# A change to a kernel

A Trainium2 kernel in raw Bass. Each change is traced through the code before it is run; then its result is given, and at the end why.

## The inputs

From the reference program:

~~~python
D_MODEL = 1024
BATCH = 1
SEQ = 256
DEPTH = 1
D_MIX = D_MODEL
ATT_HEADS = 8
ATT_KV_HEADS = 2
ATT_HEAD_DIM = D_MIX // 16
ATT_WIDTH = ATT_HEADS * ATT_HEAD_DIM
ATT_KV_WIDTH = ATT_KV_HEADS * ATT_HEAD_DIM
WINDOW = 128
MLSTM_HEADS = 4
MLSTM_WIDTH = D_MIX - ATT_WIDTH
MLSTM_HEAD_DIM = MLSTM_WIDTH // MLSTM_HEADS
MLSTM_CHUNK = 64
QK_CONV_WIDTH = 4
IN_COLS = ATT_WIDTH + 2 * ATT_KV_WIDTH + 4 * MLSTM_WIDTH + 2 * MLSTM_HEADS
X_HEADS = 4
X_HEAD_DIM = D_MODEL // X_HEADS
MEM_LEN = 256
D_FF = 2816
FFN_CONV_WIDTH = 3
RMS_EPS = 1e-6
NEG_BIG = -1e30
DEPTH_2 = 2
CHUNK = 64
N_A = max(1, DEPTH_2 // 2)
N_B = DEPTH_2 - N_A
GDN_HEADS = 8
GDN_HEAD_DIM = 128
GDN_WIDTH = GDN_HEADS * GDN_HEAD_DIM
CONV_WIDTH = 4
SB_HEADS = 16
SB_HEAD_DIM = 64
SB_WIDTH = SB_HEADS * SB_HEAD_DIM
Q_BLOCK = 128
EPS = 1e-6
_drawn_inputs = setup_inputs
def setup_inputs(seed=0):
    out = dict(first_inputs(seed))
    for name, value in second_inputs(seed + 1).items():
        if name != "x":
            out[name + "_2"] = value
    return out
def setup_inputs(seed=0):
    import zlib
    import numpy as np
    out = dict(_drawn_inputs(seed))
    spreads = {}
    factors = {'norm_mix_g': 6.434,
     'conv_qk_b': 8.0,
     'attn_sinks': 4.001,
     'norm_xattn_g': 8.0,
     'norm_mem_g': 8.0,
     'norm_ffn_g': 3.789,
     'conv_ffn_b': 5.439,
     'norm_final_g': 2.83,
     'norm_g_2': 8.0,
     'b_ada_2': 2.899,
     'a_log_a_2': 3.215,
     'o_gain_a_2': 8.0,
     'kv_norm_g_2': 8.0,
     'b_ada_kv_2': 8.0,
     'k_gain_2': 8.0,
     'q_gain_b_2': 8.0}
    for name, (base, spread) in spreads.items():
        noise = np.random.default_rng([zlib.crc32(name.encode()), seed]).standard_normal(out[name].shape)
        drawn = base * np.exp(spread * noise) if base else spread * noise
        out[name] = jnp.asarray(drawn.astype(out[name].dtype))
    for name, factor in factors.items():
        out[name] = (out[name] * factor).astype(out[name].dtype)
    return out
~~~

## The kernel

This version passes the check below. Parts that the changes do not touch are left out, as marked.

~~~python
from contextlib import ExitStack
import numpy as np
import concourse.bass as bass
from concourse import mybir
F32 = mybir.dt.float32
F32R = mybir.dt.float32r
ALU = mybir.AluOpType
ACT = mybir.ActivationFunctionType
AX = mybir.AxisListType.X
P = 128
T = 256
KC = 8
D = 1024
DFF = 2816
FC = DFF // P
EPS = 1e-6
BIG = 1e30
NRAW = 5
NHL = 3
AHEAD = 2
NTR = 6
RATE_G = 1
LNEXP = "natural_log_exp_and_others"
VEC = {}
CON = {}
def _place(table, names):
    at = 0
    for name, n in names:
        table[name] = (at, n)
        at += n
    return at
NVEC = _place(VEC, [
    ("g_mix", 8), ("g_x", 8), ("g_mem", 8), ("g_ffn", 8), ("g_fin", 8), ("g_a", 8), ("g_b", 8), ("g_kv", 8),
    ("b_ada0", 24), ("b_ada1", 24), ("b_kv", 16), ("cqk_w", 32), ("cqk_b", 8), ("cff_w", 66), ("cff_b", 22),
    ("ca_w", 96), ("o_gain", 1), ("k_gain", 1), ("q_gain", 1), ("c", 8), ("sink", 8),
    ("bi", 1), ("bf", 1), ("alog", 1), ("dt", 1)])
NCON = _place(CON, [
    ("ident", 128), ("ones", 128), ("blk", 128), ("ntri", 128), ("nones", 128),
    ("dist", 256), ("mlev", 7 * 128), ("biases", 8)])
CONR = {}
NCONR = _place(CONR, [("ident", 128), ("strict", 128), ("incl", 128)])
def constants():
    c = np.zeros((P, NCON), np.float32)
    i = np.arange(P)[:, None]
    j = np.arange(P)[None, :]
    def put(name, a):
        at, n = CON[name]
        c[:a.shape[0], at:at + a.shape[1]] = a
    put("ident", (i == j).astype(np.float32))
    put("ones", np.ones((P, P)))
    put("blk", (i // 64 == j // 64).astype(np.float32))
    put("ntri", -(i >= j).astype(np.float32))
    put("nones", -np.ones((P, P)))
    far = 1e34
    k = np.arange(256)[None, :]
    dist = i + 128 - k
    put("dist", np.where((dist >= 0) & (dist < 128), dist, far))
    lev = []
    for s in (1, 2, 4, 8, 16, 32, 64):
        lev.append(((i // (2 * s) == j // (2 * s)) & (i % (2 * s) < s) & (j % (2 * s) >= s)).astype(np.float32))
    put("mlev", np.concatenate(lev, 1))
    b = np.zeros((P, 8), np.float32)
    b[:, 0] = EPS
    b[:, 1] = 128 * EPS
    b[:, 2] = 64 * EPS
    b[:, 3] = 1.0
    put("biases", b)
    r = np.concatenate([i == j, np.where(i >= j, -BIG, 0.0), np.where(i > j, -BIG, 0.0)], 1)
    return c, r.astype(np.float32)
def columns(name):
    if name == "aq":
        return np.concatenate([np.r_[j * 64:j * 64 + 64, (j + 4) * 64:(j + 4) * 64 + 64] for j in range(4)])
    return None
def plan():
    u = []
    def add(name, first, n=1, kc=8, w=256):
        for i in range(first, first + n):
            u.append((name, i, kc, w))
    add("aq", 0, 2)
    add("akv", 0)
    add("mqk", 0, 4)
    add("mv", 0, 2)
    add("mo", 0, 2)
    add("xk", 0, 4)
    add("xv", 0, 4)
    add("wout", 0, 4)
    add("xq", 0, 4)
    add("xo", 0, 4)
    for i in range(22):
        add("up", i)
        if i % 2:
            add("ada0", i // 2)
    add("ada0", 11)
    add("down", 0, 16, 11, 128)
    ada = [("adakv", i) for i in range(8)] + [("ada1", i) for i in range(12)]
    for i in range(4):
        for part in range(3):
            add("qkva", 4 * part + i)
            add(*ada.pop(0))
    for i in range(4):
        add("za", i)
        add(*ada.pop(0))
    for a in ada:
        add(*a)
    add("outa", 0, 4)
    add("sbk", 0, 4)
    add("sbv", 0, 4)
    add("sbq", 0, 4)
    add("sbz", 0, 4)
    add("outb", 0, 4)
    return u
def unit_layout(w, kc, width):
    rows, cols = w.shape
    if kc == 8:
        a = w.reshape(8, P, cols // width, width)
        return a.transpose(2, 1, 0, 3).reshape(-1, P * kc * width)
    a = w.reshape(2, kc, P, cols // width, width)
    return a.transpose(3, 0, 2, 1, 4).reshape(-1, P * kc * width)
class Queue:
    def __init__(self, sem):
        self.sem = sem
        self.items = []
        self.count = 0
    def put(self, fn, waits=(), sig=True):
        self.items.append((fn, list(waits), sig))
        if sig:
            self.count += 1
        return (self.sem, self.count)
    def mark(self):
        fn, waits, sig = self.items[-1]
        assert sig is False
        self.items[-1] = (fn, waits, True)
        self.count += 1
        return (self.sem, self.count)
    def emit(self, eng):
        seen = {}
        for fn, waits, sig in self.items:
            need = {}
            for s, v in waits:
                need[s.name] = (s, max(v, need.get(s.name, (s, 0))[1]))
            for name, (s, v) in need.items():
                if seen.get(name, 0) < v:
                    eng.wait_ge(s, v)
                    seen[name] = v
            ins = fn(eng)
            if sig is True:
                ins.then_inc(self.sem, 1)
class Ring:
    def __init__(self, bufs):
        self.bufs = bufs
        self.free = [(i, []) for i in range(len(bufs))]
    def take(self):
        i, free = self.free.pop(0)
        return i, self.bufs[i], free
    def give(self, i, *evs):
        self.free.append((i, list(evs)))
def program(nc, xT, memT, vec, con, conr, wg1, wg2, wst, wsd, outT):
    ctx = ExitStack()
    with ctx:
        def sb(name, shape, dt=F32, c=ctx):
            return c.enter_context(nc.sbuf_tensor(name, shape, dt))
        def sem(name):
            return ctx.enter_context(nc.semaphore(name))
        PE, AC, DV, PO, SP = (Queue(sem(n)) for n in ("s_pe", "s_act", "s_dve", "s_pool", "s_sp"))
        psb = [ctx.enter_context(nc.psum_tensor(f"ps{i}", [P, 512], F32)) for i in range(8)]
        PS = Ring([b[:, :] for b in psb[:7]])
        modps = psb[7]
        raw = [sb(f"raw{i}", [P, 2048]) for i in range(NRAW)]
        whi = [sb(f"whi{i}", [P, 2048], F32R) for i in range(NHL)]
        wlo = [sb(f"wlo{i}", [P, 2048], F32R) for i in range(NHL)]
        s_raw = [sem(f"s_raw{i}") for i in range(NRAW)]
        cst = sb("cst", [P, NCON])
        crt = sb("crt", [P, NCONR], F32R)
        vc = sb("vc", [P, NVEC])
        x = sb("x", [P, KC, T])
        tmp = sb("tmp", [P, KC, T])
        p0hi = sb("p0hi", [P, KC, T], F32R)
        p0lo = sb("p0lo", [P, KC, T], F32R)
        g1 = sb("g1", [P, KC, 8])
        g2 = sb("g2", [P, KC, 16])
        cact = sb("cact", [P, 8])
        mod = sb("mod", [P, 64])
        R0, R1, R2 = (sb(f"rows{i}", [8, 512]) for i in range(3))
        cols = sb("cols", [P, 64])
        sm = sb("sm", [P, 64])
        TR = Ring([sb(f"tr{i}", [P, 512])[:, :] for i in range(NTR)])
        rs_t = sb("rs", [P, T])
        acc = sb("acc", [P, T])
        def V(name, i=0, n=1, p=P):
            at = VEC[name][0]
            return vc[0:p, at + i:at + i + n]
        def C(name, a=0, b=None, p=P):
            at, n = CON[name]
            b = n if b is None else b
            return cst[0:p, at + a:at + b]
        def CR(name):
            at, n = CONR[name]
            return crt[:, at:at + n]
        ident, ones = C("ident"), C("ones")
        def flat(a):
            return a.rearrange("p a b -> p (a b)")
        def rep(a, n):
            return a.unsqueeze(1).broadcast_to([a.shape[0], n, a.shape[1]])
        def mm(out, lhsT, rhs, start, stop, w=(), sig=False, skip=False):
            return PE.put(lambda e: e.matmul(out, lhsT, rhs, start=start, stop=stop, skip_group_check=skip), w, sig)
        def tp(out, in_, idn, w=(), sig=False):
            return PE.put(lambda e: e.transpose(out, in_, idn), w, sig)
        def act(out, in_, f, w=(), bias=None, scale=None, accum=None):
            kw = {}
            if bias is not None:
                kw["bias"] = bias
            if scale is not None:
                kw["scale"] = scale
            if accum is not None:
                kw["accum_out"] = accum
            return AC.put(lambda e: e.activation(out, in_, f, **kw), w)
        def tt(out, a, b, op, w=(), q=None):
            return (q or DV).put(lambda e: e.tensor_tensor(out, a, b, op), w)
        def ts(out, a, s1, s2, op0, op1=None, w=(), q=None):
            if op1 is None:
                return (q or DV).put(lambda e: e.tensor_scalar(out, a, s1, None, op0), w)
            return (q or DV).put(lambda e: e.tensor_scalar(out, a, s1, s2, op0, op1), w)
        def stt(out, a, s, b, op0, op1, w=()):
            return DV.put(lambda e: e.scalar_tensor_tensor(out=out, in0=a, scalar=s, in1=b, op0=op0, op1=op1), w)
        def cp(out, a, w=(), q=None):
            if q is AC:
                return act(out, a, ACT.Copy, w)
            return (q or DV).put(lambda e: e.tensor_copy(out, a), w)
        def recip(out, a, w=()):
            return DV.put(lambda e: e.reciprocal(out, a), w)
        def rmax(out, a, w=()):
            return DV.put(lambda e: e.reduce_max(out, a, AX), w)
        def scan(out, a, b, op0, op1, w=()):
            return DV.put(lambda e: e.tensor_tensor_scan(out, a, b, 0.0, op0, op1), w)
        def quiet(q, fn, w=()):
            q.put(fn, w, "quiet")
            q.count -= 1
        def table():
            quiet(AC, lambda e: e.preload_act_table_set(LNEXP))
        def fence():
            return [(q.sem, q.count) for q in (PE, AC, DV, PO)]
        s_in = {n: sem("s_in_" + n) for n in ("x", "mem", "vec", "con", "conr", "g")}
        def load(name, dst, src):
            quiet(AC, lambda e: e.dma_start(dst, src).then_inc(s_in[name], 16))
        load("x", x[:, :, :], xT)
        load("vec", vc[:, :], vec)
        load("con", cst[:, :], con)
        L = {n: (s_in[n], 16) for n in s_in}
        L["g"] = (s_in["g"], 32)
        units = plan()
        src_at = []
        na = nb = 0
        for name, i, kc, w in units:
            if kc == 8:
                src_at.append(wst[na])
                na += 1
            else:
                src_at.append(wsd[nb])
                nb += 1
        st = {"load": 0, "prep": 0, "unit": 0, "part": 0, "hl": 0}
        rawfree = {}
        hl_of = {}
        hl_done = [[] for _ in range(NHL)]
        done = {}
        oper = {}
        handler = {}
        cur = {}
        def load_units():
            while st["load"] < len(units) and (st["load"] < NRAW or st["load"] - NRAW in rawfree):
                k = st["load"]
                st["load"] += 1
                kc, w = units[k][2], units[k][3]
                dst, src, s = raw[k % NRAW][:, 0:kc * w], src_at[k], s_raw[k % NRAW]
                quiet(SP, lambda e, dst=dst, src=src, s=s: e.dma_start(dst, src).then_inc(s, 16),
                      rawfree.get(k - NRAW, ()))
        def arrived(k):
            return (s_raw[k % NRAW], 16 * (k // NRAW + 1))
        def is_ada(k):
            return units[k][0].startswith("ada")
        def prep_unit():
            k = st["prep"]
            st["prep"] += 1
            if is_ada(k):
                return
            n = units[k][2] * units[k][3]
            i = st["hl"] % NHL
            st["hl"] += 1
            r = raw[k % NRAW][:, 0:n]
            e1 = act(whi[i][:, 0:n], r, ACT.Copy, [arrived(k)] + hl_done[i])
            e2 = tt(wlo[i][:, 0:n], r, whi[i][:, 0:n].bitcast(F32), ALU.subtract, [e1] + hl_done[i])
            hl_of[k] = (i, e1, e2)
            rawfree[k] = [e1, e2]
            hl_done[i] = None
            load_units()
        def products(bank, wh, wl, hi, lo, c, form, w, k0, first, last, ws):
            ev = None
            for m in range(max(1, w // P) if form == "B" else 2):
                out = bank[:, m * T:(m + 1) * T] if form == "B" else bank[:, m * w:(m + 1) * w]
                for n, (wx, ax) in enumerate(((wh, hi), (wh, lo), (wl, hi))):
                    if form == "B":
                        a, b = wx[:, c, m * P:(m + 1) * P], ax[:, k0 + c, :]
                    else:
                        a, b = ax[:, k0 + c, m * P:(m + 1) * P], wx[:, c, :]
                    end = m == (w // P if form == "B" else 2) - 1 and n == 2
                    ev = mm(out, a, b, first and m == 0 and n == 0, last and end, ws, sig=last and end,
                            skip=True)
                    ws = ()
            return ev
        def step():
            k = st["unit"]
            name, i, kc, w = units[k]
            if st["part"] == 0:
                while st["prep"] <= min(k + AHEAD, len(units) - 1):
                    prep_unit()
            if is_ada(k):
                r = raw[k % NRAW][:, :].rearrange("p (k w) -> p k w", k=KC)
                col = {"ada0": 0, "ada1": 24, "adakv": 48}[name] + 2 * i
                ws = [arrived(k), e_cact] + mod_read
                for m in range(2):
                    for c in range(KC):
                        ev = mm(modps[:, col + m:col + m + 1], r[:, c, m * P:(m + 1) * P], cact[:, c:c + 1],
                                c == 0, c == KC - 1, ws, sig=(c == KC - 1 and m == 1))
                        ws = ()
                rawfree[k] = [ev]
                load_units()
                done[name, i] = ev
                st["unit"] += 1
                return
            hi, lo, ready, form = oper[name]
            n, e1, e2 = hl_of[k]
            wh = whi[n][:, 0:kc * w].rearrange("p (k w) -> p k w", k=kc)
            wl = wlo[n][:, 0:kc * w].rearrange("p (k w) -> p k w", k=kc)
            k0 = 0
            more = False
            if kc != 8:
                k0 = kc * (i % 2)
                more = i % 2 == 0
            if st["part"] == 0:
                if k0 == 0:
                    cur["r"], cur["bank"], cur["free"] = PS.take()
                else:
                    cur["free"] = []
            ws = list(cur["free"]) + [e1, e2]
            parts = 4
            per = -(-kc // parts)
            c0 = st["part"] * per
            for c in range(c0, min(c0 + per, kc)):
                first, last = c == 0 and k0 == 0, c == kc - 1 and not more
                if form == "AB":
                    b_ = cur["bank"]
                    for j, f in enumerate("BA"):
                        for m in range(1 if f == "B" else 2):
                            for q, (wx, ax) in enumerate(((wh, hi), (wh, lo), (wl, hi))):
                                if f == "B":
                                    o_, a, b = b_[:, 0:T], wx[:, c, 0:P], ax[:, c, :]
                                else:
                                    o_ = b_[:, T + m * P:T + (m + 1) * P]
                                    a, b = ax[:, c, m * P:(m + 1) * P], wx[:, c, P:2 * P]
                                end = last and f == "A" and m == 1 and q == 2
                                ev = mm(o_, a, b, c == 0 and f == "B" and q == 0, end, ws + ready[c], sig=end,
                                        skip=True)
                                ws = []
                else:
                    ev = products(cur["bank"], wh, wl, hi, lo, c, form, w, k0, first, last, ws + ready[k0 + c])
                ws = []
            st["part"] += 1
            if st["part"] == parts:
                if more:
                    ev = PE.mark()
                hl_done[n] = [ev]
                st["part"] = 0
                st["unit"] += 1
                if not more:
                    done[name, i] = ev
                    handler[name](i, cur["r"], cur["bank"], ev)
        def at(name, i=0):
            return next(k for k, u in enumerate(units) if u[0] == name and u[1] == i)
        def run_to(k):
            while st["unit"] < k:
                step()
        def blend(gens, width, limit, rate=1):
            gens, active, parked = list(gens), [], []
            while gens or active or parked:
                while gens and len(active) < width:
                    active.append(gens.pop(0))
                for g in list(parked):
                    if next(g, "end") == "end":
                        parked.remove(g)
                for g in list(active):
                    said = next(g, "end")
                    if said is not None:
                        active.remove(g)
                        if said == "park":
                            parked.append(g)
                for _ in range(rate):
                    if st["unit"] < limit:
                        step()
        accst = {"free": []}
        def square_pair(i, src, evs):
            t, s, free = TR.take()
            a = act(s, flat(src[:, 2 * i:2 * i + 2, :]), ACT.Square, list(evs) + free)
            if i == 0:
                d = tt(acc[:, :], s[:, 0:T], s[:, T:2 * T], ALU.add, [a] + accst["free"])
            else:
                d = tt(s[:, 0:T], s[:, 0:T], s[:, T:2 * T], ALU.add, [a])
                d = tt(acc[:, :], acc[:, :], s[:, 0:T], ALU.add, [d, accst["d"]])
            accst["d"] = d
            TR.give(t, d)
        def rstd():
            r, bank, free = PS.take()
            ev = mm(bank[:, 0:T], ones, acc[:, :], True, True, [accst["d"], L["con"]] + free, sig=True)
            accst["free"] = [ev]
            table()
            a1 = act(rs_t[:, :], bank[:, 0:T], ACT.Ln, [ev, L["con"]] + accst.get("rs", []),
                     bias=C("biases", 0, 1), scale=1.0 / D)
            a2 = act(rs_t[:, :], rs_t[:, :], ACT.Exp, [a1], scale=-0.5)
            PS.give(r, a1)
            return a2
        def split(hi, lo, src, w):
            a = act(hi, src, ACT.Copy, w)
            d = tt(lo, src, hi.bitcast(F32), ALU.subtract, [a] + list(w))
            return [a, d]
        def apply_gain(e, src, gname, hi, lo, war, ready, twar=()):
            for i in range(4):
                s = slice(2 * i, 2 * i + 2)
                for c in (2 * i, 2 * i + 1):
                    d = stt(tmp[:, c, :], src[:, c, :], V(gname, c), rs_t[:, :], ALU.mult, ALU.mult,
                            [e, L["vec"]] + list(twar))
                ready[2 * i][:] = split(flat(hi[:, s, :]), flat(lo[:, s, :]), flat(tmp[:, s, :]), [d] + list(war))
                ready[2 * i + 1][:] = ready[2 * i]
            accst["rs"] = [d]
        def apply_mod(e, src, A, B, hi, lo, war, ready, evm, keep=None, twar=()):
            keep = tmp if keep is None else keep
            for i in range(4):
                s = slice(2 * i, 2 * i + 2)
                d = tt(keep[:, s, :], src[:, s, :], rep(rs_t[:, :], 2), ALU.mult, [e] + list(twar))
                for c in (2 * i, 2 * i + 1):
                    a = act(keep[:, c, :], keep[:, c, :], ACT.Identity, [d, evm], scale=A(c), bias=B(c))
                ready[2 * i][:] = split(flat(hi[:, s, :]), flat(lo[:, s, :]), flat(keep[:, s, :]), [a] + list(war))
                ready[2 * i + 1][:] = ready[2 * i]
            accst["rs"] = [d]
        def fresh(n=8):
            return [[] for _ in range(n)]
        def conv(bank, wname, war, chunk, taps, ev, outs, bias=None):
            for m, out in enumerate(outs):
                e = act(out, bank[:, m * T:(m + 1) * T], ACT.Identity, [ev, L["vec"]] + list(war),
                        scale=V(wname, (chunk + m) * taps + taps - 1),
                        bias=(0.0 if bias is None else V(bias, chunk + m)))
            es = []
            for m, out in enumerate(outs):
                d = e
                for s in range(1, taps):
                    d = stt(out[:, s:T], bank[:, m * T:(m + 1) * T - s], V(wname, (chunk + m) * taps + taps - 1 - s),
                            out[:, s:T], ALU.mult, ALU.add, [d])
                es.append(d)
            return es
        def residual(gate=None, square=True):
            def f(i, r, bank, ev):
                if gate is None:
                    dst = flat(x[:, 2 * i:2 * i + 2, :])
                    d = tt(dst, bank, dst, ALU.add, [ev])
                else:
                    for m in range(2):
                        c = 2 * i + m
                        d = stt(x[:, c, :], bank[:, m * T:(m + 1) * T], gate(c), x[:, c, :],
                                ALU.mult, ALU.add, [ev])
                PS.give(r, d)
                if square:
                    square_pair(i, x, [d])
            return f
        def exhaust(g):
            for _ in g:
                pass
        e_cact = act(cact[:, :], V("c", 0, 8), ACT.Silu, [L["vec"]])
        mod_read = []
        rp0 = fresh()
        rp1 = fresh()
        sm_free = {}
        ph = ExitStack()
        m_x = sb("m_x", [P, KC, T], c=ph)
        p1hi = sb("p1hi", [P, KC, T], F32R, ph)
        p1lo = sb("p1lo", [P, KC, T], F32R, ph)
        xk = sb("xk", [P, KC, T], c=ph)
        pa = ExitStack()
        aqT = sb("aqT", [P, 4, T], c=pa)
        akT = sb("akT", [P, T], c=pa)
        av = sb("av", [P, 2, P], c=pa)
        mqk = sb("mqk", [P, 8, T], c=pa)
        mv = sb("mv", [P, 2, 512], c=pa)
        smo = sb("smo", [P, 4, T], c=pa)
        crf = flat(smo[:, :, :])[:, 0:NCONR]
        load("conr", crf, conr)
        load("g", g1[:, :, :], wg1)
        load("g", g2[:, :, :], wg2)
        load("mem", m_x[:, :, :], memT)
        load_units()
        for i in range(4):
            square_pair(i, x, [L["x"]])
        e = rstd()
        apply_gain(e, x, "g_mix", p0hi, p0lo, [], rp0)
        e_cr = cp(crt[:, :], crf, [L["conr"]])
        h1_all = list(rp0[7])
        ev_ = {}
        def h_aq(i, r, bank, ev):
            ev_["aq"] = act(flat(aqT[:, 2 * i:2 * i + 2, :]), bank, ACT.Copy, [ev], scale=0.125)
            PS.give(r, ev_["aq"])
        def h_akv(i, r, bank, ev):
            ev_["ak"] = cp(akT[:, :], bank[:, 0:T], [ev], AC)
            ev_["av"] = cp(flat(av[:, :, :]), bank[:, T:2 * T], [ev, ev_["ak"]], DV)
            PS.give(r, ev_["av"])
        def h_mqk(i, r, bank, ev):
            es = conv(bank, "cqk_w", [], 2 * i, 4, ev, [mqk[:, 2 * i + m, :] for m in range(2)], "cqk_b")
            PS.give(r, *es)
            v = flat(mqk[:, 2 * i:2 * i + 2, :])
            ev_["mqk"] = act(v, v, ACT.Silu, es)
        def h_mv(i, r, bank, ev):
            ev_["mv"] = cp(mv[:, :, i * 256:(i + 1) * 256], bank.rearrange("p (t w) -> p t w", t=2), [ev], DV)
            PS.give(r, ev_["mv"])
        def h_mo(i, r, bank, ev):
            ev_["smo"] = act(flat(smo[:, 2 * i:2 * i + 2, :]), bank, ACT.Sigmoid, [ev, e_cr])
            PS.give(r, ev_["smo"])
        xvv = flat(m_x[:, :, :]).rearrange("p (t w) -> p t w", t=2)
        def h_xk(i, r, bank, ev):
            ev_["xk"] = cp(flat(xk[:, 2 * i:2 * i + 2, :]), bank, [ev], AC)
            PS.give(r, ev_["xk"])
        def h_xv(i, r, bank, ev):
            ev_["xv"] = cp(xvv[:, :, i * 256:(i + 1) * 256], bank.rearrange("p (t w) -> p t w", t=2), [ev] + mem_done)
            PS.give(r, ev_["xv"])
# ... lines 529 to 537 left out
        def mlstm_gates():
# ... lines 539 to 548 left out
            e = act(R0[0:4, 0:T], R0[0:4, 0:T], ACT.Ln, [e], bias=C("biases", 3, 4, p=4))
            d = ts(R0[0:4, T:2 * T], gb[0:4, T:2 * T], V("bf", p=4), 0.0, ALU.add, ALU.min, [evg, e])
            d = tt(R0[0:4, T:2 * T], R0[0:4, T:2 * T], R0[0:4, 0:T], ALU.subtract, [d, e])
            dB = scan(R1[0:4, 0:T], C("ones", 0, 1, p=4).broadcast_to([4, T]), R0[0:4, T:2 * T], ALU.mult, ALU.add, [d])
# ... lines 553 to 564 left out
        def mem_norm():
            for i in range(4):
                square_pair(i, m_x, [L["mem"]])
            yield
            e = rstd()
            yield
            apply_gain(e, m_x, "g_mem", p1hi, p1lo, [], rp1, [ev_["tmpfree"]])
            mem_done.extend([accst["rs"][0]])
        slopes = [2.0 ** (-(h + 1)) for h in range(8)]
        def window(j):
            heads = []
            for hh in (j, j + 4):
# ... lines 577 to 595 left out
                x3 = act(sm[:, o + 6:o + 8], nm, ACT.Exp, [en], bias=V("sink", hh))
                heads.append((hh, base, o, t, s2, [x1, x2, x3]))
            yield
            for hh, base, o, t, s2, xs in heads:
# ... lines 600 to 606 left out
            for hh, base, o, t, s2, xs in heads:
                r, bank, free = PS.take()
                for b in range(3):
                    ev = tp(bank[:, b * P:(b + 1) * P], s2[:, b * P:(b + 1) * P], ident,
                            sm_free[o] + free if b == 0 else (), sig=(b == 2))
                TR.give(t, ev)
                t2, pt, sfree = TR.take()
                ec = cp(pt[:, 0:384], bank[:, 0:384], [ev] + sfree, AC)
                PS.give(r, ec)
                pts.append((base, t2, pt, ec))
            yield
            ro, ob, free = PS.take()
# ... lines 619 to 626 left out
            PS.give(ro, ec)
            while ("mo", 1) not in done:
                yield "park"
            rp0[j][:] = split(p0hi[:, j, :], p0lo[:, j, :], aqT[:, j, :], [ec, done["mo", 1]])
# ... lines 631 to 681 left out
        def h_xq(i, r, bank, ev):
            ev_["xq"] = act(flat(xq[:, 2 * i:2 * i + 2, :]), bank, ACT.Copy, [ev] + pa_fence, scale=0.0625)
            PS.give(r, ev_["xq"])
# ... lines 685 to 687 left out
        def cross(h):
            while ("xq", h) not in done:
                yield
            pts = []
            for b in range(2):
# ... lines 693 to 705 left out
                sm_free[o] = [e5]
                pts.append((t, s2, e5))
            yield
            yield
# ... lines 710 to 729 left out
            PS.give(r, ec)
            while ("xq", 3) not in done:
                yield "park"
            xo_in[2 * h][:] = split(flat(p0hi[:, 2 * h:2 * h + 2, :]), flat(p0lo[:, 2 * h:2 * h + 2, :]), dst,
# ... lines 734 to 749 left out
        def h_up(c, r, bank, ev):
            t, g, sfree = TR.take()
            es = conv(bank, "cff_w", sfree, c, 3, ev, [g[:, 0:T]], "cff_b")
            e = act(g[:, 0:T], g[:, 0:T], ACT.Silu, es)
            d = tt(g[:, T:2 * T], g[:, 0:T], bank[:, T:2 * T], ALU.mult, [e])
            PS.give(r, d)
            zr[c][:] = split(zhi[:, c, :], zlo[:, c, :], g[:, T:2 * T], [d] + pb_fence)
            TR.give(t, *zr[c])
        def h_down(i, r, bank, ev):
            c = i // 2
            ev_["x"] = d = tt(x[:, c, :], bank[:, 0:T], x[:, c, :], ALU.add, [ev])
            PS.give(r, d)
            if c % 2:
                square_pair(c // 2, x, [d])
# ... lines 764 to 771 left out
        m0 = tt(mod[:, 0:24], modps[:, 0:24], V("b_ada0", 0, 24), ALU.add, [done["ada0", 11]])
        mod_read.append(m0)
        m1 = stt(mod[:, 8:16], mod[:, 8:16], 1.0, V("g_a", 0, 8), ALU.add, ALU.mult, [m0])
        for c in range(KC):
# ... lines 776 to 795 left out
        def h_qkva(u, r, bank, ev):
            if u < 8:
                dst = qT if u < 4 else kT
                i = u % 4
                es = conv(bank, "ca_w", pf_fence, 2 * u, 4, ev, [dst[:, 2 * i + m, :] for m in range(2)])
                PS.give(r, *es)
                dv = flat(dst[:, 2 * i:2 * i + 2, :])
                silu_ev[u] = act(dv, dv, ACT.Silu, es)
            else:
                t, vt, sfree = TR.take()
                es = conv(bank, "ca_w", sfree, 2 * u, 4, ev, [vt[:, m * T:(m + 1) * T] for m in range(2)])
# ... lines 807 to 809 left out
        def h_za(i, r, bank, ev):
            ev_["sz"] = act(flat(sz[:, 2 * i:2 * i + 2, :]), bank, ACT.Silu, [ev] + pf_fence)
            PS.give(r, ev_["sz"])
        handler["qkva"], handler["za"] = h_qkva, h_za
        G = {}
        def gdn_gates():
# ... lines 816 to 830 left out
            e = act(R0[:, :], R0[:, :], ACT.Ln, [e], bias=C("biases", 3, 4, p=8))
            d1 = ts(R1[:, 0:T], b_, 0.0, None, ALU.min, w=[evg, e] + pb_fence)
            d1 = tt(R1[:, 0:T], R1[:, 0:T], R0[:, 0:T], ALU.subtract, [d1, e])
            d2 = ts(R1[:, T:2 * T], a_, V("dt", p=8), 0.0, ALU.add, ALU.max, [evg])
# ... lines 835 to 858 left out
        def gdn(i):
            Am, Lm, Tm, Um, Xm = work[i % 2]
            hs = (2 * i, 2 * i + 1)
            while ("qkva", 8 + i) not in done or "c3" not in G:
                yield
            table()
            for n, dst in enumerate((qT, kT)):
# ... lines 866 to 869 left out
                ev = mm(bank, ones, sq, True, True, [e1] + free, sig=True)
                e2 = act(sq, bank, ACT.Ln, [ev], scale=(1.0 if n else 128.0), bias=C("biases", 1 - n, 2 - n))
                PS.give(r, e2)
                e3 = act(sq, sq, ACT.Exp, [e2], scale=-0.5)
# ... lines 874 to 888 left out
            for n, h in enumerate(hs):
# ... lines 890 to 900 left out
                PS.give(r, e)
                es.append((t, et, e))
            yield
            r, bank, free = PS.take()
# ... lines 905 to 910 left out
            for n, h in enumerate(hs):
                r, bank, free = PS.take()
                for m in range(4):
                    b = m % 2
                    rhs = (kT if m < 2 else qT)[:, h, b * P:(b + 1) * P]
                    ev = mm(bank[:, m * P:(m + 1) * P], kT[:, h, b * P:(b + 1) * P], rhs, True, True,
                            [e_n] + free, sig=(m == 3))
# ... lines 918 to 921 left out
            def masked(l, w):
                return tt(Lm[:, :, :].rearrange("p (h c) t -> p h c t", h=2),
                          Am[:, :, 0:T].rearrange("p h (c t) -> p h c t", c=2),
                          C("mlev", l * P, (l + 1) * P).unsqueeze(1).unsqueeze(1).broadcast_to([P, 2, 2, P]),
                          ALU.mult, w, PO)
# ... lines 927 to 930 left out
            for l in range(1, 7):
# ... lines 932 to 942 left out
                last_x = [ev]
                eX = cp(flat(Xm[:, :, :]), bank, [ev], AC if l % 2 else DV)
                PS.give(r, eX)
                yield
# ... lines 947 to 1011 left out
            TR.give(t, d)
            while ("za", 3) not in done:
                yield "park"
            d = tt(f2(qT), f2(qT), f2(sz), ALU.mult, [d, ev_["sz"]])
# ... lines 1016 to 1040 left out
        def norm_q():
            yield
            apply_mod(e_rs, x, lambda c: mod[:, 32 + c:33 + c], lambda c: mod[:, 24 + c:25 + c], p0hi, p0lo,
                      [done["outa", 3]], hb, m1, twar=hk_all)
        hn = {}
        def head_norm(name, dst, gname, scale, bias):
            def f(i, r, bank, ev):
                def g():
# ... lines 1049 to 1059 left out
                    TR.give(t, hn[name, i])
                tail.append(g())
            return f
        tail = []
        def tails():
            while ("sbq", 3) not in done or tail:
                for g in list(tail):
                    if next(g, "end") == "end":
                        tail.remove(g)
                yield
        def h_sbv(i, r, bank, ev):
            ev_["sv"] = cp(sv_[:, :, i * 256:(i + 1) * 256], bank.rearrange("p (t w) -> p t w", t=2),
                           [ev] + pg_fence, DV)
            PS.give(r, ev_["sv"])
        def h_sbz(i, r, bank, ev):
            ev_["sbz", i] = act(flat(sz_[:, 2 * i:2 * i + 2, :]), bank, ACT.Silu, [ev] + pg_fence)
            PS.give(r, ev_["sbz", i])
# ... lines 1077 to 1084 left out
        def stick(j):
            while ("q", j // 2) not in hn:
                yield
            hd = []
            for hh in range(2):
# ... lines 1090 to 1100 left out
                d = stt(l1[:, 0:384], bank[:, 0:384], 0.0, l1[:, 0:384], ALU.max, ALU.add, [e])
                hd.append((base, r, bank, t, l1, d))
                yield
            wts = []
            for base, r, bank, t, l1, d in hd:
# ... lines 1106 to 1109 left out
                PS.give(r, e)
                wts.append((base, t, l1, e))
            yield
            ro, ob, ofree = PS.take()
# ... lines 1114 to 1121 left out
            PS.give(ro, d)
            while ("sbz", 3) not in done:
                yield "park"
            d = tt(sq_[:, j, :], sq_[:, j, :], sz_[:, j, :], ALU.mult, [d, ev_["sbz", j // 2]])
# ... lines 1126 to 1131 left out
        def h_outb(i, r, bank, ev):
            for m in range(2):
                c = 2 * i + m
                d = stt(x[:, c, :], bank[:, m * T:(m + 1) * T], mod[:, 40 + c:41 + c], x[:, c, :],
                        ALU.mult, ALU.add, [ev])
            PS.give(r, d)
            quiet(SP, lambda e: e.dma_start(outT[:, 2 * i:2 * i + 2, :], x[:, 2 * i:2 * i + 2, :])
                  .then_inc(s_out, 16), [d])
        handler["outb"] = h_outb
        run_to(len(units))
        pq.close()
        block = ctx.enter_context(nc.Block())
        @block.sync
        def _(e):
            SP.emit(e)
            e.wait_ge(s_out, 64)
        @block.scalar
        def _(e):
            AC.emit(e)
        @block.vector
        def _(e):
            DV.emit(e)
        @block.gpsimd
        def _(e):
            PO.emit(e)
        @block.tensor
        def _(e):
            PE.emit(e)
def kernel(**inp):
# ... lines 1161 to 1163 left out
    def colsof(v, n):
        return np.ascontiguousarray(np.asarray(v).reshape(n, P).T)
    vec = np.zeros((P, NVEC), np.float32)
    def put(name, a):
        at, n = VEC[name]
        a = np.asarray(a)
        vec[:a.shape[0], at:at + a.shape[1]] = a
# ... lines 1171 to 1181 left out
    def taps(w):
        k, c = w.shape
        return w.reshape(k, c // P, P).transpose(2, 1, 0).reshape(P, -1)
# ... lines 1185 to 1190 left out
    put("k_gain", np.tile(f["k_gain_2"].reshape(64, 1), (2, 1)))
    put("q_gain", np.tile(f["q_gain_b_2"].reshape(64, 1), (2, 1)))
# ... lines 1193 to 1213 left out
    }
    laid = {n: unit_layout(w, 11 if n == "down" else 8, 128 if n == "down" else 256) for n, w in mats.items()}
    order = plan()
    wst = np.stack([laid[n][i] for n, i, kc, w in order if kc == 8]).reshape(-1, P, 2048)
    wsd = np.stack([laid[n][i] for n, i, kc, w in order if kc != 8]).reshape(-1, P, 1408)
    def act_layout(a):
        return np.ascontiguousarray(a.reshape(T, KC, P).transpose(2, 1, 0))
    def gate_layout(w):
        return np.ascontiguousarray(w.reshape(KC, P, -1).transpose(1, 0, 2))
# ... lines 1223 to 1228 left out
    args = [nc.dram_tensor(n, a.shape, F32, kind="ExternalInput").ap() for n, a in arrays.items()]
    args.append(nc.dram_tensor("outT", (P, KC, T), F32, kind="ExternalOutput").ap())
# ... lines 1231 to 1235 left out
~~~

## The check

Each version is built for the chip and then run in the instruction-level simulator with its race detector on. The run must end, and the outputs must be finite and agree with the reference within bounds. A version can fail by a data race, a semaphore race, a deadlock, NaN or inf, wrong values, a read of memory that it has not written, or a refusal by the build. The simulator fills memory that was never written with NaN and refuses most reads of bytes that still belong to an earlier tile. The race detector takes semaphore waits and drains, with what follows from them, as order. Queue order serves between TensorE's matmuls and transposes, except in the row-tile case below; on another engine it does not order a compute instruction's write after an earlier compute instruction's read, whatever the distance. It also counts as data races, when nothing orders them, two engines on one PSUM bank and 32-partition quadrant, reads included; two matmuls from different row tiles of one tiling mode into one bank and quadrant; and two Pool instructions in which different Q7 cores both read or both write the same 16 partitions, the cores being counted from each operand's start partition. A wait on an engine's compute instruction covers its earlier compute instructions. Most reads of SBUF or PSUM bytes last written under another tensor's name are refused, padding included.

## Change 1, to the kernel above

~~~diff
--- before.py
+++ after.py
@@ -17,7 +17,6 @@
 BIG = 1e30
 NRAW = 5
 NHL = 3
-AHEAD = 2
 NTR = 6
 RATE_G = 1
 LNEXP = "natural_log_exp_and_others"
@@ -257,6 +256,9 @@
             else:
                 src_at.append(wsd[nb])
                 nb += 1
+        real = []
+        for u in units:
+            real.append((real[-1] if real else 0) + (not u[0].startswith("ada")))
         st = {"load": 0, "prep": 0, "unit": 0, "part": 0, "hl": 0}
         rawfree = {}
         hl_of = {}
@@ -310,7 +312,7 @@
             k = st["unit"]
             name, i, kc, w = units[k]
             if st["part"] == 0:
-                while st["prep"] <= min(k + AHEAD, len(units) - 1):
+                while st["prep"] < len(units) and (st["prep"] <= k or real[st["prep"]] - real[k] < NHL):
                     prep_unit()
             if is_ada(k):
                 r = raw[k % NRAW][:, :].rearrange("p (k w) -> p k w", k=KC)
~~~

### Trace

1. Hunks in order.
 - Hunk 1 deletes the constant `AHEAD`. Its only printed use is the line hunk 3 replaces.
 - Hunk 2 adds `real`, a Python list giving the inclusive count of non-ada units. It touches no chip memory.
 - Hunk 3 changes the bound of the prep loop in `step()`. It moves when `prep_unit` enqueues the ACT copy to `whi[i]`, waiting on `arrived(k)` (`s_raw`, 16 per load), and the DVE subtract to `wlo[i]`, waiting on the copy's `e1`.

2. Question: can a prep reach a `whi`/`wlo` slot whose `hl_done[i]` is still None? Real unit number R uses slot (R-1) mod 3. At a real unit k with `real[k]`=R, preps go to R+2, whose slot was last used by R-1, and R-1 has been stepped. At an ada unit, R itself is stepped and the furthest is again R+2. So `hl_done[n] = [ev]` always precedes the reuse, and a list is added to a list. The bound also keeps `st["prep"] < len(units)`, so `real` is not overrun.

3. First trips. At k=0 the preps are 0, 1, 2 (differences 0, 1, 2), as before. `load_units()` has already queued loads 0 to 4. Nothing differs while no ada is near.

4. Question: can a prep run ahead of the load it waits for? The load of p is queued only when `st["load"] - NRAW in rawfree`. A real unit enters `rawfree` at its prep, but an ada only at its step (`rawfree[k] = [ev]`). So the danger is p-5 being an ada not yet stepped.
 - Up section, k=up0: real units up1 (k+1) and up2 (k+3). From up1: up2 at k+2 and up3 at k+3. Here p-5 < k, so the load is queued.
 - End of up, with up20 = a: a+1 is up21, a+2 and a+3 are adas, a+4 is down0, a+5 is down1. At a, p reaches a+4, and a-1 is a stepped ada. At a+1, p reaches a+5, and `rawfree[a]` exists from its prep. Closed.
 - qkva alternating with ada: at real k, p reaches k+4, and k-1 is stepped. At ada k, real p reaches k+3. Closed.

5. Last trip of that plan. The ada list holds 8+12=20; 12 go with qkva and 4 with za, so 4 remain. With z = za3: z-2 is za2, z-1 is an ada, z+1 to z+5 are adas (one paired, four left), z+6 is outa0, z+7 is outa1. At za2, `real` differences are za3 1, the adas 1, outa0 2. Since 2 < 3, outa0 is prepped at part 0 of za2. The old bound stopped at z. Load z+6 needs `rawfree[z+1]`, an ada eight real-unit parts and one ada step later. At za3, outa1 (z+7) is prepped too, needing ada z+2.

6. Does it hurt, given that the load is queued later on SP, a separate queue? The chain is: ACT's `whi` copy for outa0 waits on `s_raw[(z+6)%5]`; that DMA waits for the PE event of ada z+1; PE reaches ada z+1 only after everything queued ahead of it. Meanwhile ACT stands at the copy and DVE at the subtract that waits on `e1`. The Trainium skill's PSUM page says the ScalarE and VectorE queues are strict FIFO and MATMULs start in program order, so nothing overtakes.

7. So the question is whether PE holds, between za2 part 0 and ada z+1, a wait on ACT or DVE work queued after the outa0 prep. The weight matmuls alone do not: za3's operands were prepped earlier, and ada z+1 waits only for its load, `e_cact` and `mod_read`. But `blend` advances each generator once between steps at rate 1. `gdn(i)` starts when `("qkva", 8 + i)` is done, and its `while ("za", 3) not in done: yield "park"` shows it meant to overlap za.

8. `gdn(3)` becomes free after qkva 11, the last qkva. The steps to za2 are one ada, four za0, one ada, four za1 and one ada, about 11; ada z+1 comes 9 steps later. `gdn` has opening yields, six levels with at least one yield each, and unseen yields after them. In a level, `eX = cp(flat(Xm[:, :, :]), bank, [ev], AC if l % 2 else DV)` produces an operand for later matmuls. Such a matmul in that window waits on ACT or DVE stuck behind outa0's prep, and ada z+1 is behind that matmul: a cycle. The blend call, the matmul consuming `Xm` and part of `gdn` are left out, so the exact step is not shown, though an active gdn across nine consecutive steps is strongly indicated.

9. Remaining places. Outa units onward have no ada, so the bound equals the old one. Data ordering is unchanged: `hl_done[i]`, `arrived(k)` and `rawfree` still guard every buffer, so no race is added.

10. Weighing: slots and memory are sound, but the look-ahead jumps five adas and waits on a load that PE must release. The forecast is a hang around za2/za3. It would be avoided only if no gdn PE work waiting on ACT or DVE fell in that window.

Verdict before the run: it deadlocks (chance of passing: 9 in 100).

### Result

The version deadlocked.

~~~text
DeadlockException: Deadlock detected!
simulate(): machine quiescent with 57 timeline(s) still parked — deadlock:
  core 0 I-1367: parked on SemWait { wait: SyncWait { sync_type: semaphore, id: 107, ant_name: Some("s_raw2"), wait_mode: sem_ge_imm, wait_value: Some(384), wait_reg: None }, receive_overhead_ns: 8 }
  core 0 I-3023: parked on SemWait { wait: SyncWait { sync_type: semaphore, id: 101, ant_name: Some("s_act"), wait_mode: sem_ge_imm, wait_value: Some(467), wait_reg: None }, receive_overhead_ns: 7 }
[cut]
~~~

## Trying a fix

Steps 5 and 6 found it: `s_raw2` at 384 is arrival 24 on buffer 2, unit 117, `outa` 0, whose load needs ada unit 112. The `s_act` 467 waiter is unidentified, the message being cut. Preps must stop at `st["load"]`, in the loop bound itself.

~~~diff
--- before.py
+++ after.py
@@ -313,5 +313,5 @@
             name, i, kc, w = units[k]
             if st["part"] == 0:
-                while st["prep"] < len(units) and (st["prep"] <= k or real[st["prep"]] - real[k] < NHL):
+                while st["prep"] < st["load"] and real[st["prep"]] - real[k] < NHL:
                     prep_unit()
             if is_ada(k):
~~~

Each prep now waits on a load already queued, whose own waits are on earlier queued work, so no cycle remains. At unit 109 the preps stop before 115; unit 117 follows at step 113, after ada 112 is queued. Units up to `k` are always loaded, so none is skipped, and `hl_done` stays a list. The remaining risk is a second fault, in left-out code, that the deadlock hid; it looks small. Chance of passing: 94 in 100.

The patched version passed the check.

The run confirms that holding preps below `st["load"]` ends the deadlock and that no second fault was hidden; the patched version was not run on a chip. It cures the fault: a prep can no longer wait on a load not yet queued. Given up are only the early preps of `outa` 0 at za2 and of `outa` 1 at za3, which now come at units 113 and 114; the count by `real` stays. No other printed place needs mending.

## Why change 1 failed

The rule comes from the code's buffer ring, with the strict FIFO of ScalarE and VectorE: no queue may wait on a load that PE work still to come must release, where that PE work waits behind the same queue. Before the change `AHEAD = 2` protected these lines: the former unit of a prepped unit's buffer was at most k - 3, already stepped. A chip would hang as well (not run).

The trace in hindsight. Step 5 decided it: the recount gives za2 at 109, za3 at 111, and the ada that must release the buffer, which the trace calls z+1, at 112. The nine steps, the five adas and the old stop at za3 also recount correctly. Step 7 left out that a unit's first part also waits for `cur["free"]`, a bank release that may lie on ACT, and that `gdn(i)` also waits for `"c3"` in `G`. Steps 7 and 8 rest on the left-out blend call and on left-out `gdn` lines for the matmul that closes the cycle; the result settles that some such wait exists, but not which. The patched version passes with the look-ahead still counted by `real`, which fits the trace's finding that the slots are sound.

To carry over. When prefetch depth is counted in one class of units while the buffer ring counts all of them, check where the look-ahead spans the most skipped units that every prepped unit's buffer is released by work already queued, or by work that does not wait behind the prep.
